# A change to a kernel

A Trainium2 kernel in Tile. Each change is traced through the code before it is run; then its result is given, and at the end why.

## The inputs

From the reference program:

~~~python
D_MODEL = 2048
BATCH = 1
SEQ = 256
DEPTH = 1
D_SSM = 1024
SSM_GROUP = 16
N_SSM_GROUPS = D_SSM // SSM_GROUP
SSM_STATE = 64
DT_MIN = 1e-3
DT_MAX = 1e-1
N_HEADS = 8
HEAD_DIM = 128
D_ATT = N_HEADS * HEAD_DIM
Q_BLOCK = 128
N_BRANCHES = 2
D_IN_PROJ = D_SSM + 3 * D_ATT + N_BRANCHES * D_MODEL
N_EXPERT_GROUPS = 4
EXPERTS_PER_GROUP = 8
N_EXPERTS = N_EXPERT_GROUPS * EXPERTS_PER_GROUP
TOP_K_IN_GROUP = 2
D_FF_EXPERT = 512
EPS = 1e-6
kernel_name = "hybrid_s5_stickbreaking_hmoe_block"
~~~

The reference program's inputs, by name, type and shape:

~~~text
x: float32 [1, 256, 2048]
attn_norm_g: float32 [1, 2048]
w_in: float32 [1, 2048, 8192]
lambda_re: float32 [1, 64, 64]
lambda_im: float32 [1, 64, 64]
log_dt: float32 [1, 64]
ssm_b_re: float32 [1, 64, 64, 16]
ssm_b_im: float32 [1, 64, 64, 16]
ssm_c_re: float32 [1, 64, 16, 64]
ssm_c_im: float32 [1, 64, 16, 64]
ssm_d: float32 [1, 1024]
w_glu: float32 [1, 1024, 1024]
q_norm_g: float32 [1, 128]
k_norm_g: float32 [1, 128]
w_branch_ssm: float32 [1, 1024, 2048]
w_branch_att: float32 [1, 1024, 2048]
w_out: float32 [1, 2048, 2048]
ffn_norm_g: float32 [1, 2048]
router_group_w: float32 [1, 2048, 4]
router_group_b: float32 [1, 4]
router_expert_w: float32 [1, 2048, 32]
router_expert_b: float32 [1, 32]
expert_w_gate: float32 [1, 32, 2048, 512]
expert_w_up: float32 [1, 32, 2048, 512]
expert_w_down: float32 [1, 32, 512, 2048]
~~~

## The kernel

This version passes the check below.

~~~python
import math
from contextlib import ExitStack
import concourse.bass as bass
import concourse.tile as tile
from concourse import mybir
from concourse._compat import with_exitstack
from concourse.masks import make_identity
F32 = mybir.dt.float32
F32R = mybir.dt.float32r
I32 = mybir.dt.int32
AF = mybir.ActivationFunctionType
OP = mybir.AluOpType
AX = mybir.AxisListType
PSUM = bass.MemoryType.PSUM
P = 128
T = 256
D = 2048
EPS = 1e-6
NE = 32
CAP = 32
BIG = 1.0e4
NEG = -1.0e30
MAGIC = 12582912.0
@with_exitstack
def hybrid_block(ctx, tc, A, out):
    nc = tc.nc
    vec, act, pe, sp, pool = nc.vector, nc.scalar, nc.tensor, nc.sync, nc.gpsimd
    U = [ctx.enter_context(tc.tile_pool(name=f"u{i}", bufs=1)) for i in range(10)]
    def unit(i, shape, dt, name):
        return U[i].tile(shape, dt, name=name, tag="u")
    def slot(h, shape, dt, name):
        return U[6].tile(shape, dt, name=name, tag=f"h{h}")
    cp = ctx.enter_context(tc.tile_pool(name="cp", bufs=1))
    wctx = ExitStack()
    wp = wctx.enter_context(tc.tile_pool(name="wp", bufs=3))
    pacc = ctx.enter_context(tc.tile_pool(name="pacc", bufs=4, space=PSUM))
    pbg = ctx.enter_context(tc.tile_pool(name="pbg", bufs=2, space=PSUM))
    ctx.enter_context(tc.manual_schedule())
    def acc_tile(name="acc"):
        return pacc.tile([P, 512], F32, name=name, tag="acc")
    def bg_tile(k):
        return pbg.tile([P, 512], F32, name="bg" + "ab"[k], tag="bg" + "ab"[k])
    blocks = []
    def add_block(src, nk, begin, mm, fin):
        blocks.append((src, nk, begin, mm, fin))
    subs = []
    raw_t, hl_t = {}, {}
    def dma(i):
        if i >= len(subs):
            return
        src, s = subs[i][:2]
        raw_t[i] = wp.tile([P, 2, 512], F32, name="raw", tag="raw")
        sp.dma_start(raw_t[i], src[:, 2 * s:2 * s + 2, :])
    def split(i):
        if i >= len(subs):
            return
        raw = raw_t.pop(i)
        h = wp.tile([P, 2, 512], F32R, name="wh", tag="wh")
        l = wp.tile([P, 2, 512], F32R, name="wl", tag="wl")
        act.copy(h, raw)
        vec.tensor_tensor(l, raw, h, op=OP.subtract)
        hl_t[i] = (h, l)
    xh = unit(0, [P, 16, T], F32R, "xh")
    xl = unit(1, [P, 16, T], F32R, "xl")
    xT = unit(4, [P, 16, T], F32, "xT")
    g1 = cp.tile([P, 16], F32, name="g1")
    small = cp.tile([P, 3, 32], F32, name="lamdt")
    dsk = cp.tile([P, 8], F32, name="dsk")
    qkg = cp.tile([P, 2], F32, name="qkg")
    g2 = cp.tile([P, 16], F32, name="g2")
    wrg = cp.tile([P, 16, 36], F32, name="wrg")
    rbias = cp.tile([P, 36], F32, name="rbias")
    ident = cp.tile([P, P], F32, name="ident")
    make_identity(nc, ident)
    ones = cp.tile([P, P], F32, name="ones")
    pool.memset(ones, 1.0)
    uge = cp.tile([P, P], F32, name="uge")
    pool.affine_select(out=uge, in_=ones, pattern=[[-1, P]], compare_op=OP.is_ge, fill=0.0,
                       base=0, channel_multiplier=1)
    ult = cp.tile([P, P], F32, name="ult")
    pool.affine_select(out=ult, in_=ones, pattern=[[1, P]], compare_op=OP.is_gt, fill=0.0,
                       base=0, channel_multiplier=-1)
    nmask = cp.tile([P, P], F32, name="nmask")
    pool.memset(nmask, 0.0)
    pool.affine_select(out=nmask, in_=nmask, pattern=[[1, P]], compare_op=OP.is_gt, fill=NEG,
                       base=0, channel_multiplier=-1)
    iota = cp.tile([P, 32], F32, name="iota")
    pool.iota(iota, pattern=[[1, 32]], base=0, channel_multiplier=0, allow_small_or_imprecise_dtypes=True)
    iotan = cp.tile([P, 32], F32, name="iotan")
    vec.tensor_scalar(iotan, iota, -BIG, None, op0=OP.add)
    desc = cp.tile([P, 8], F32, name="desc")
    vec.tensor_scalar(desc, iota[:, 0:8], -1.0, 8.0, op0=OP.mult, op1=OP.add)
    def rsqrt(y, v, t):
        act.activation(t, v, AF.Sqrt)
        vec.reciprocal(y, t)
        vec.tensor_tensor(t, y, y, op=OP.mult)
        vec.tensor_tensor(t, t, v, op=OP.mult)
        vec.tensor_scalar(t, t, -0.5, 1.5, op0=OP.mult, op1=OP.add)
        vec.tensor_tensor(y, y, t, op=OP.mult)
    rstd = cp.tile([P, 2], F32, name="rstd")
    rstdB = cp.tile([P, T], F32, name="rstdB")
    uy = unit(2, [P, 2, 8, T], F32, "uy")
    uT, yT = uy[:, 0], uy[:, 1]
    prog = {"step": 0}
    def b_orient(src, nk, lh, ll, fin, flag=None):
        st = {}
        def begin():
            if flag:
                need(flag)
            st["a"] = [acc_tile() for _ in range(2)]
        def mm(s, h, l):
            for kk in range(2):
                k = 2 * s + kk
                for t in range(2):
                    a = st["a"][t]
                    tt = slice(t * P, t * P + P)
                    pe.matmul(a, lh(k)[:, tt], h[:, kk], start=(k == 0), stop=False)
                    pe.matmul(a, lh(k)[:, tt], l[:, kk], start=False, stop=False)
                    pe.matmul(a, ll(k)[:, tt], h[:, kk], start=False, stop=(k == nk - 1))
        add_block(src, nk, begin, mm, lambda: fin(st["a"]))
    def a_orient(src, nk, rh, rl, fin, banks, flag=None):
        st = {}
        def begin():
            if flag:
                need(flag)
            st["a"] = banks()
        def mm(s, h, l):
            for kk in range(2):
                k = 2 * s + kk
                for m in range(4):
                    a = st["a"][m][:, 0:T]
                    mc = slice(m * P, m * P + P)
                    pe.matmul(a, h[:, kk, mc], rh(k), start=(k == 0), stop=False)
                    pe.matmul(a, h[:, kk, mc], rl(k), start=False, stop=False)
                    pe.matmul(a, l[:, kk, mc], rh(k), start=False, stop=(k == nk - 1))
        add_block(src, nk, begin, mm, lambda: fin(st["a"]))
    acc4 = lambda: [acc_tile() for _ in range(4)]
    bg4 = lambda: [bg_tile(0), bg_tile(0), bg_tile(1), bg_tile(1)]
    def u_fin(n):
        def f(a):
            for m in range(4):
                vec.tensor_tensor(uT[:, 4 * n + m, :], a[m][:, 0:T], rstdB, op=OP.mult)
            if n == 1:
                prog["u"] = True
        return f
    for n in range(2):
        a_orient(A["win"][n], 16, lambda k: xh[:, k], lambda k: xl[:, k], u_fin(n), bg4 if n == 0 else acc4)
    S = {}
    def qkv_fin(which, half):
        def f(a):
            if which == 0 and half == 0:
                S["vq"] = unit(9, [P, 4, 1024], F32, "vq")
                S["qk"] = unit(3, [P, 2, 2, 1024], F32, "qk")
            if which == 2 and half == 0:
                S["v"] = S["vq"][:, 0:2]
            for t in range(2):
                dst = (S["v"][:, t] if which == 2 else S["qk"][:, which, t])[:, 512 * half:512 * half + 512]
                act.activation(dst, a[t], AF.Copy, scale=rstd[:, t:t + 1])
            prog[("qkv", which, half)] = True
        return f
    for which in range(3):
        for half in range(2):
            b_orient(A["win"][2 + 2 * which + half], 16, lambda k: xh[:, k], lambda k: xl[:, k], qkv_fin(which, half))
    def gate_fin(which, n):
        def f(a):
            if n == 0:
                need("qkT" if which == 1 else "att")
                S["gate", which] = unit(3 if which == 1 else 4, [P, 2, D], F32, f"gate{which}")
            for t in range(2):
                act.activation(S["gate", which][:, t, 512 * n:512 * n + 512], a[t], AF.Sigmoid,
                               scale=rstd[:, t:t + 1])
        return f
    for n in range(4):
        b_orient(A["win"][12 + n], 16, lambda k: xh[:, k], lambda k: xl[:, k], gate_fin(1, n))
    YA = {}
    def att_fin(n):
        def f(a):
            c = slice(512 * n, 512 * n + 512)
            for t in range(2):
                g = S["gate", 1][:, t, c]
                vec.tensor_tensor(g, a[t], g, op=OP.mult)
        return f
    for n in range(4):
        b_orient(A["wba"][n], 8, lambda k: YA[k][0], lambda k: YA[k][1], att_fin(n), "att")
    for n in range(4):
        b_orient(A["win"][8 + n], 16, lambda k: xh[:, k], lambda k: xl[:, k], gate_fin(0, n))
    def glu_fin(n):
        def f(a):
            if n == 0:
                ys = unit(7, [P, 2, 8, T], F32R, "ys")
                S["ys"] = (ys[:, 0], ys[:, 1])
            for m in range(4):
                b = 4 * n + m
                act.activation(uT[:, b], a[m][:, 0:T], AF.Sigmoid)
                vec.tensor_tensor(uT[:, b], uT[:, b], yT[:, b], op=OP.mult)
                act.copy(S["ys"][0][:, b], uT[:, b])
                vec.tensor_tensor(S["ys"][1][:, b], uT[:, b], S["ys"][0][:, b], op=OP.subtract)
        return f
    for n in range(2):
        a_orient(A["wglu"][n], 8, lambda k: S["z"][0][:, k], lambda k: S["z"][1][:, k], glu_fin(n), acc4, "z")
    def ssm_fin(n):
        def f(a):
            c = slice(512 * n, 512 * n + 512)
            if n == 0:
                S["mh"] = unit(0, [P, 16, T], F32R, "mh")
                S["ml"] = unit(1, [P, 16, T], F32R, "ml")
            for t in range(2):
                g = S["gate", 0][:, t, c]
                m = S["gate", 1][:, t, c]
                vec.tensor_tensor(g, a[t], g, op=OP.mult)
                vec.tensor_tensor(m, m, g, op=OP.add)
            for t in range(2):
                later(1, lambda t=t: merge_tr(n, t))
        return f
    def merge_tr(n, t):
        ps = bg_tile(t)
        for i in range(4):
            k = 4 * n + i
            pe.transpose(ps[:, P * i:P * i + P], S["gate", 1][:, t, P * k:P * k + P], ident)
        tt = slice(P * t, P * t + P)
        pv = ps.rearrange("p (i c) -> p i c", i=4)
        act.copy(S["mh"][:, 4 * n:4 * n + 4, tt], pv)
        vec.tensor_tensor(S["ml"][:, 4 * n:4 * n + 4, tt], pv, S["mh"][:, 4 * n:4 * n + 4, tt], op=OP.subtract)
    for n in range(4):
        b_orient(A["wbs"][n], 8, lambda k: S["ys"][0][:, k], lambda k: S["ys"][1][:, k], ssm_fin(n))
    ssq = cp.tile([P, 2, 4], F32, name="ssq")
    def out_fin(n):
        def f(a):
            c = slice(512 * n, 512 * n + 512)
            x2 = S["x2"]
            if n == 0:
                xt2 = unit(2, [P, 4, 4, T], F32, "xt2")
                S["xt2"] = [xt2[:, i] for i in range(4)]
                S["lg"] = [bg_tile(1), bg_tile(1)]
            for t in range(2):
                vec.tensor_tensor(x2[:, t, c], x2[:, t, c], a[t], op=OP.add)
            for t in range(2):
                later(1, lambda t=t: x2_tr(n, t))
            for t in range(2):
                later(2, lambda t=t: route_mm(n, t))
        return f
    def x2_tr(n, t):
        ps = bg_tile(0)
        for i in range(4):
            k = 4 * n + i
            pe.transpose(ps[:, P * i:P * i + P], S["x2"][:, t, P * k:P * k + P], ident)
        act.copy(S["xt2"][n][:, :, P * t:P * t + P], ps.rearrange("p (i c) -> p i c", i=4))
        junk = slot(n, [P, 512], F32, "junk")
        act.activation(junk, S["x2"][:, t, 512 * n:512 * n + 512], AF.Square, accum_out=ssq[:, t, n:n + 1])
    def route_mm(n, t):
        for i in range(4):
            k = 4 * n + i
            pe.matmul(S["lg"][t][:, 0:36], S["xt2"][n][:, i, P * t:P * t + P], wrg[:, k], start=(k == 0), stop=(k == 15))
    for n in range(4):
        b_orient(A["wout"][n], 16, lambda k: S["mh"][:, k], lambda k: S["ml"][:, k], out_fin(n))
    for bi, (src, nk, begin, mm, fin) in enumerate(blocks):
        for s in range(nk // 2):
            subs.append((src, s, nk, begin, mm, fin))
    def x_prep(c):
        ks = slice(4 * c, 4 * c + 4)
        for k in range(4 * c, 4 * c + 4):
            vec.tensor_scalar(xT[:, k], xT[:, k], g1[:, k:k + 1], None, op0=OP.mult)
        act.copy(xh[:, ks], xT[:, ks])
        vec.tensor_tensor(xl[:, ks], xT[:, ks], xh[:, ks], op=OP.subtract)
    sp.dma_start(g1, A["g1"])
    sp.dma_start(xT[:, 0:4], A["xT"][:, 0:4])
    dma(0)
    dma(1)
    for c in range(1, 4):
        sp.dma_start(xT[:, 4 * c:4 * c + 4], A["xT"][:, 4 * c:4 * c + 4])
        if c == 1:
            dma(2)
    x_prep(0)
    split(0)
    dma(3)
    split(1)
    dma(4)
    BC = unit(8, [P, 8, 32, 16], F32, "BC")
    xtok = unit(3, [P, 2, D], F32, "xtok")
    def side_loads():
        pool.dma_start(small, A["lamdt"])
        pool.dma_start(BC[:, 0:4], A["bc"])
        for t in range(2):
            pool.dma_start(xtok[:, t], A["x"][t])
        pool.dma_start(dsk, A["ssm_d"])
        pool.dma_start(qkg, A["qkg"])
        pool.dma_start(g2, A["g2"])
        pool.dma_start(wrg, A["wr"])
        pool.dma_start(rbias, A["rb"])
    rtmp = cp.tile([P, 3, 2], F32, name="rtmp")
    def init_stats():
        side_loads()
        for _ in range(3):
            yield 0
        for t in range(2):
            act.activation(xtok[:, t], xtok[:, t], AF.Square, accum_out=rtmp[:, 0, t:t + 1])
        vec.tensor_scalar(rtmp[:, 1], rtmp[:, 0], 1.0 / D, EPS, op0=OP.mult, op1=OP.add)
        rsqrt(rstd, rtmp[:, 1], rtmp[:, 2])
        yield 2.0
        ps = bg_rst = acc_tile("rsb")
        for t in range(2):
            pe.transpose(ps[:, P * t:P * t + P], rstd[:, t:t + 1].to_broadcast([P, P]), ident)
        vec.tensor_copy(rstdB, ps[:, 0:T])
        yield 0.5
        vec.tensor_tensor(wrg, wrg, g2[:, :, None].to_broadcast([P, 16, 36]), op=OP.mult)
        vec.tensor_scalar(qkg[:, 0:1], qkg[:, 0:1], float(P) ** -0.5, None, op0=OP.mult)
        yield 0.8
    coef = [cp.tile([P, 2, 2, 16], F32, name=f"coef{h}") for h in range(2)]
    prod = [cp.tile([P, 2, 2, 16], F32, name=f"prod{h}") for h in range(2)]
    def ssm():
        sm = unit(7, [P, 40, 32], F32, "sm")
        smi = cp.tile([P, 32], I32, name="smi")
        cnt = [0]
        def new():
            cnt[0] += 1
            return sm[:, cnt[0] - 1]
        def tt(o, a, b, op):
            vec.tensor_tensor(o, a, b, op=op)
            return o
        def mul(a, b, o=None):
            return tt(new() if o is None else o, a, b, OP.mult)
        def dexp(x):
            xc, n, r, p = new(), new(), new(), new()
            vec.tensor_scalar(xc, x, -87.0, 88.0, op0=OP.max, op1=OP.min)
            vec.tensor_scalar(n, xc, 1.0 / math.log(2.0), MAGIC, op0=OP.mult, op1=OP.add)
            vec.tensor_scalar(n, n, -MAGIC, None, op0=OP.add)
            vec.scalar_tensor_tensor(r, n, -0.693359375, xc, op0=OP.mult, op1=OP.add)
            vec.scalar_tensor_tensor(r, n, 2.12194440e-4, r, op0=OP.mult, op1=OP.add)
            vec.tensor_scalar(p, r, 1.0 / 5040, None, op0=OP.mult)
            for c in (1.0 / 720, 1.0 / 120, 1.0 / 24, 1.0 / 6, 0.5, 1.0):
                vec.scalar_tensor_tensor(p, p, c, r, op0=OP.add, op1=OP.mult)
            vec.tensor_scalar(p, p, 1.0, None, op0=OP.add)
            vec.tensor_scalar(n, n, 127.0, 8388608.0, op0=OP.add, op1=OP.mult)
            vec.tensor_copy(smi, n)
            return mul(p, smi.bitcast(F32))
        lr, li, ldt = small[:, 0], small[:, 1], small[:, 2]
        dt = dexp(ldt)
        yield 2.5
        mag = dexp(mul(lr, dt))
        yield 2.5
        th, n, r, sn, sh = mul(li, dt), new(), new(), new(), new()
        vec.tensor_scalar(n, th, 1.0 / (2 * math.pi), MAGIC, op0=OP.mult, op1=OP.add)
        vec.tensor_scalar(n, n, -MAGIC, None, op0=OP.add)
        vec.scalar_tensor_tensor(r, n, -6.28125, th, op0=OP.mult, op1=OP.add)
        vec.scalar_tensor_tensor(r, n, -(2 * math.pi - 6.28125), r, op0=OP.mult, op1=OP.add)
        vec.tensor_scalar(r, r, 3.1415925, -3.1415925, op0=OP.min, op1=OP.max)
        act.activation(sn, r, AF.Sin)
        act.activation(sh, r, AF.Sin, scale=0.5)
        cs = mul(sh, sh)
        vec.tensor_scalar(cs, cs, -2.0, 1.0, op0=OP.mult, op1=OP.add)
        ar, ai = mul(mag, cs), mul(mag, sn)
        yield 2.5
        den, t = mul(lr, lr), mul(li, li)
        tt(den, den, t, OP.add)
        vec.reciprocal(den, den)
        nr = new()
        vec.tensor_scalar(nr, ar, -1.0, None, op0=OP.add)
        cr, ci, t2 = mul(nr, lr), mul(ai, lr), new()
        tt(cr, cr, mul(ai, li, t), OP.add)
        tt(ci, ci, mul(nr, li, t2), OP.subtract)
        mul(cr, den, cr)
        mul(ci, den, ci)
        a2r, a2i = mul(ar, ar), mul(ar, ai)
        tt(a2r, a2r, mul(ai, ai, t), OP.subtract)
        vec.tensor_scalar(a2i, a2i, 2.0, None, op0=OP.mult)
        for h in range(2):
            hs = slice(16 * h, 16 * h + 16)
            vec.tensor_copy(coef[h][:, 0, 0], a2r[:, hs])
            vec.tensor_copy(coef[h][:, 0, 1], a2i[:, hs])
            vec.tensor_scalar(coef[h][:, 1, 0], a2i[:, hs], -1.0, None, op0=OP.mult)
            vec.tensor_copy(coef[h][:, 1, 1], a2r[:, hs])
        yield 3.5
        def bc(a):
            return a[:, :, None].to_broadcast([P, 32, 16])
        bre, bim, t1, t2 = (BC[:, 4 + i] for i in range(4))
        BBD = unit(9, [P, 4, 32, 32], F32, "BBD")
        CBD = unit(5, [P, 4, 32, 32], F32, "CBD")
        pool.memset(BBD.rearrange("p a b c -> p (a b c)"), 0.0)
        pool.memset(CBD.rearrange("p a b c -> p (a b c)"), 0.0)
        def diag(X, s, g):
            return X[64 * g:64 * g + 64, s, :, 16 * g:16 * g + 16]
        def part(a, g):
            return a[64 * g:64 * g + 64]
        Br, Bi, Cr, Ci = (BC[:, i] for i in range(4))
        tt(t1, Br, bc(cr), OP.mult)
        tt(t2, Bi, bc(ci), OP.mult)
        tt(bre, t1, t2, OP.subtract)
        yield 1.8
        tt(t1, Bi, bc(cr), OP.mult)
        tt(t2, Br, bc(ci), OP.mult)
        tt(bim, t1, t2, OP.add)
        for g in range(2):
            act.copy(diag(BBD, 0, g), part(bre, g))
            act.copy(diag(BBD, 1, g), part(bim, g))
        yield 1.8
        for (s, x0, x1, op) in ((2, bre, bim, OP.subtract), (3, bim, bre, OP.add)):
            tt(t1, x0, bc(ar), OP.mult)
            tt(t2, x1, bc(ai), OP.mult)
            for g in range(2):
                tt(diag(BBD, s, g), part(t1, g), part(t2, g), op)
            yield 2.4
        for g in range(2):
            act.copy(diag(CBD, 0, g), part(Cr, g))
            act.mul(diag(CBD, 1, g), part(Ci, g), -1.0)
        tt(t1, Cr, bc(ar), OP.mult)
        tt(t2, Ci, bc(ai), OP.mult)
        for g in range(2):
            tt(diag(CBD, 2, g), part(t1, g), part(t2, g), OP.subtract)
        yield 2.4
        tt(t1, Cr, bc(ai), OP.mult)
        tt(t2, Ci, bc(ar), OP.mult)
        for g in range(2):
            vec.scalar_tensor_tensor(diag(CBD, 3, g), part(t1, g), -1.0, part(t2, g), op0=OP.mult, op1=OP.subtract)
        yield 2.4
        yield 0
        BT = unit(4, [P, 8, 4, P], F32, "BT")
        for b in range(8):
            ps = bg_tile(1)
            for s in range(4):
                pe.transpose(ps[:, P * s:P * s + P], BBD[:, s, 4 * b:4 * b + 4, :].rearrange("p a c -> p (a c)"), ident)
            act.copy(BT[:, b], ps.rearrange("p (s c) -> p s c", s=4))
            yield 0.7
        CB = cp.tile([P, 8, 32], F32, name="CB")
        ps = bg_tile(1)
        for b in range(8):
            for j in range(4):
                for s in range(2):
                    pe.matmul(ps[32 * j:32 * j + 32, 32 * b:32 * b + 32], BBD[:, s, 4 * b + j], CBD[:, s, 4 * b + j],
                              start=(s == 0), stop=(s == 1), tile_position=(0, 32 * j))
            if b % 4 == 3:
                yield 1.0
        act.copy(CB, ps[:, 0:T].rearrange("p (b c) -> p b c", b=8))
        while "u" not in prog:
            yield 0
        yield 0
        Vs = [unit(7 + h, [P, P, 2, 16], F32, f"Vs{h}") for h in range(2)]
        for b in range(8):
            tiles = [bg_tile(0), bg_tile(0), bg_tile(1), bg_tile(1)]
            for ri in range(2):
                for (s, par) in ((2 + ri, 0), (ri, 1)):
                    for j in range(4):
                        js = slice(32 * j, 32 * j + 32)
                        pe.matmul(tiles[j][:, P * ri:P * ri + P], BT[js, b, s], uT[js, b, par::2],
                                  start=(par == 0), stop=(par == 1), tile_position=(32 * j, 0))
            for j in range(4):
                src = tiles[j][:, 0:T].rearrange("p (r c) -> p c r", r=2)
                dst = Vs[b // 4][:, :, :, 4 * (b % 4) + j]
                act.copy(dst, src)
            yield 0
        for c in range(1, P):
            for h in range(2):
                X = Vs[h]
                vec.tensor_tensor(prod[h], X[:, c - 1][:, :, None, :].to_broadcast([P, 2, 2, 16]), coef[h], op=OP.mult)
            for h in range(2):
                vec.tensor_tensor(Vs[h][:, c], Vs[h][:, c], prod[h][:, 0], op=OP.add)
            for h in range(2):
                vec.tensor_tensor(Vs[h][:, c], Vs[h][:, c], prod[h][:, 1], op=OP.add)
            yield 0.69
        yield 0
        for b in range(8):
            ps = bg_tile(0)
            X = Vs[b // 4]
            for par in (1, 0):
                for si in range(3 if par == 0 else 2):
                    for j in range(4):
                        js = slice(32 * j, 32 * j + 32)
                        i = 4 * (b % 4) + j
                        if par == 1:
                            pe.matmul(ps[js, P:2 * P], CBD[:, si, 4 * b + j], X[:, :, si, i],
                                      start=(si == 0), stop=(si == 1), tile_position=(0, 32 * j))
                        elif si == 0:
                            pe.matmul(ps[js, 0:P], CB[js, b], uT[js, b, 0::2], start=True, stop=False,
                                      tile_position=(32 * j, 32 * j))
                        else:
                            pe.matmul(ps[js, 1:P], CBD[:, 1 + si, 4 * b + j], X[:, 0:P - 1, si - 1, i],
                                      start=False, stop=(si == 2), tile_position=(0, 32 * j))
            pt = lambda a: a.rearrange("p (c t) -> p t c", t=2)
            vec.scalar_tensor_tensor(pt(yT[:, b]), pt(uT[:, b]), dsk[:, b:b + 1],
                                     ps[:, 0:T].rearrange("p (t c) -> p t c", t=2), op0=OP.mult, op1=OP.add)
            yield 0.4
        prog["y"] = True
        zz = unit(5, [P, 2, 8, T], F32R, "zz")
        S["z"] = (zz[:, 0], zz[:, 1])
        c0 = math.sqrt(2.0 / math.pi) * 0.044715
        for b in range(0, 8, 2):
            y, w = yT[:, b:b + 2], uT[:, b:b + 2]
            act.activation(w, y, AF.Square)
            vec.scalar_tensor_tensor(w, w, 1.0 / 0.044715, y, op0=OP.add, op1=OP.mult)
            act.activation(w, w, AF.Tanh, scale=c0)
            vec.tensor_scalar(y, y, 0.5, None, op0=OP.mult)
            vec.scalar_tensor_tensor(y, w, 1.0, y, op0=OP.add, op1=OP.mult)
            act.copy(S["z"][0][:, b:b + 2], y)
            vec.tensor_tensor(S["z"][1][:, b:b + 2], y, S["z"][0][:, b:b + 2], op=OP.subtract)
            yield 2.0
        prog["z"] = True
    hst = cp.tile([P, 3, 2, 2, 8], F32, name="hst")
    def attention():
        while ("qkv", 1, 1) not in prog:
            yield 0
        yield 0
        qk = S["qk"]
        for a in range(2):
            for t in range(2):
                sq = S["vq"][:, 2 + t].rearrange("p (h d) -> p h d", h=8)
                act.activation(S["vq"][:, 2 + t], qk[:, a, t], AF.Square)
                vec.tensor_reduce(hst[:, 0, a, t], sq, axis=AX.X, op=OP.add)
                yield 1.1
        vec.tensor_scalar(hst[:, 0], hst[:, 0], 1.0 / P, EPS, op0=OP.mult, op1=OP.add)
        rsqrt(hst[:, 1], hst[:, 0], hst[:, 2])
        yield 1.5
        yield 0
        for a in range(2):
            for t in range(2):
                q3 = qk[:, a, t].rearrange("p (h d) -> p h d", h=8)
                vec.tensor_tensor(q3, q3, hst[:, 1, a, t][:, :, None].to_broadcast([P, 8, P]), op=OP.mult)
                yield 1.1
        yield 0
        QT = [slot(h, [P, 2, T], F32, f"qkT{h}") for h in range(8)]
        for h in range(8):
            ps = bg_tile(1)
            for a in range(2):
                for t in range(2):
                    pe.transpose(ps[:, T * a + P * t:T * a + P * t + P], qk[:, a, t, P * h:P * h + P], ident)
            for a in range(2):
                act.activation(QT[h][:, a], ps[:, T * a:T * a + T], AF.Copy, scale=qkg[:, a:a + 1])
            yield 0.6
        prog["qkT"] = True
        while ("qkv", 2, 1) not in prog:
            yield 0
        v = S["v"]
        AT = unit(4, [P, 3, 2, 512], F32, "AT")
        for h0 in range(0, 8, 2):
            z, e, s = AT[:, 0], AT[:, 1, :, 0:384], AT[:, 2, :, 0:384]
            for i in range(2):
                h = h0 + i
                ps = bg_tile(1)
                pe.matmul(ps[:, 0:T], QT[h][:, 1, 0:P], QT[h][:, 0], start=True, stop=True)
                pe.matmul(ps[:, T:T + P], QT[h][:, 1, P:T], QT[h][:, 0, P:T], start=True, stop=True)
                act.copy(z[:, i, P:T], ps[:, P:T])
                vec.tensor_tensor(z[:, i].rearrange("p (a b) -> p a b", a=2)[:, :, 0:P],
                                  ps.rearrange("p (a b) -> p a b", a=2)[:, :, 0:P],
                                  nmask[:, None, :].to_broadcast([P, 2, P]), op=OP.add)
                yield 0.5
            zz = z[:, :, 0:384]
            act.activation(e, zz, AF.Abs)
            act.activation(e, e, AF.Exp, scale=-1.0)
            act.activation(e, e, AF.Ln, bias=1.0)
            yield 0.8
            vec.scalar_tensor_tensor(s, zz, 0.0, e, op0=OP.max, op1=OP.add)
            yield 1.0
            yield 0
            for i in range(2):
                ps = bg_tile(0)
                pe.matmul(ps[:, 0:T], uge, s[:, i, 0:T], start=True, stop=False)
                pe.matmul(ps[:, P:T], ones, s[:, i, T:384], start=False, stop=True)
                pe.matmul(ps[:, T:384], uge, s[:, i, T:384], start=True, stop=True)
                vec.tensor_tensor(zz[:, i], zz[:, i], ps[:, 0:384], op=OP.subtract)
                yield 0.6
            act.activation(e, zz, AF.Exp)
            yield 0
            yield 0
            ps = bg_tile(1)
            for i in range(2):
                h = h0 + i
                vs = slice(P * h, P * h + P)
                pe.matmul(ps[:, T * i:T * i + T], v[:, 0, vs], e[:, i, 0:T], start=True, stop=False)
                pe.matmul(ps[:, T * i + P:T * i + T], v[:, 1, vs], e[:, i, T:384], start=False, stop=True)
            for i in range(2):
                h = h0 + i
                y = slot(h, [P, 2, T], F32R, f"ya{h}")
                act.copy(y[:, 0], ps[:, T * i:T * i + T])
                vec.tensor_tensor(y[:, 1], ps[:, T * i:T * i + T], y[:, 0], op=OP.subtract)
                YA[h] = (y[:, 0], y[:, 1])
            yield 0.8
        prog["att"] = True
    ring = [U[i] for i in (8, 5, 7, 4, 3, 1)]
    pieces = [(e, i) for e in range(NE) for i in range(6)]
    ptile = {}
    nextp = [0]
    def load_piece():
        n = nextp[0]
        if n >= len(pieces):
            return
        e, i = pieces[n]
        tl = ring[n % len(ring)].tile([P, 4, 1024], F32, name="ew", tag="u")
        if i < 4:
            sp.dma_start(tl, A["wgu"][e][:, 4 * i:4 * i + 4, :])
        else:
            sp.dma_start(tl, A["wd"][e][:, 4 * (i - 4):4 * (i - 4) + 4, :])
        ptile[e, i] = tl
        nextp[0] += 1
    gens = [init_stats(), attention(), ssm()]
    pend = []
    def later(d, f):
        pend.append((prog["step"] + d, f))
    def run_pend():
        k = 0
        while k < len(pend):
            if pend[k][0] <= prog["step"]:
                pend.pop(k)[1]()
            else:
                k += 1
    def need(flag):
        while flag not in prog:
            assert gens
            for g in list(gens):
                if next(g, None) is None:
                    gens.remove(g)
    credit = 0.0
    nsub = len(subs)
    first_out = nsub - 32
    for i in range(nsub):
        prog["step"] = i
        src, s, nk, begin, mm, fin = subs[i]
        if i in (1, 3, 5):
            x_prep((i + 1) // 2)
        split(i + 2)
        dma(i + 5)
        if s == 0:
            begin()
        h, l = hl_t.pop(i)
        mm(s, h, l)
        run_pend()
        if s == nk // 2 - 1:
            fin()
        credit = min(credit + 1.45, 1.45)
        for g in list(gens):
            while credit > 0:
                c = next(g, None)
                if c is None:
                    gens.remove(g)
                    break
                if c == 0:
                    break
                credit -= c
        if i == first_out - 24:
            S["x2"] = unit(9, [P, 2, D], F32, "x2")
            for t in range(2):
                sp.dma_start(S["x2"][:, t], A["x"][t])
        if i >= first_out + 2 and i % 5 == 0 and nextp[0] < 5:
            load_piece()
    while pend:
        prog["step"] += 1
        run_pend()
    x2 = S["x2"]
    wctx.close()
    rt = ctx.enter_context(tc.tile_pool(name="rt", bufs=1, reuse_waits="tile"))
    w2 = ctx.enter_context(tc.tile_pool(name="w2", bufs=1, reuse_waits="tile"))
    ring.append(w2)
    r2 = cp.tile([P, 4, 2], F32, name="r2")
    vec.tensor_reduce(r2[:, 0], ssq, axis=AX.X, op=OP.add)
    vec.tensor_scalar(r2[:, 1], r2[:, 0], 1.0 / D, EPS, op0=OP.mult, op1=OP.add)
    rsqrt(r2[:, 2], r2[:, 1], r2[:, 3])
    rs2 = r2[:, 2]
    lg = rt.tile([P, 2, 36], F32, name="lgs")
    for t in range(2):
        vec.scalar_tensor_tensor(lg[:, t], S["lg"][t][:, 0:36], rs2[:, t:t + 1], rbias, op0=OP.mult, op1=OP.add)
    R1 = rt.tile([P, 12, 2], F32, name="R1")
    R4 = rt.tile([P, 3, 2, 4], F32, name="R4")
    R8 = rt.tile([P, 6, 2, 8], F32, name="R8")
    R32 = rt.tile([P, 5, 2, 4, 8], F32, name="R32")
    def bcl(a, n):
        return a[:, :, None].to_broadcast([P, 2, n])
    def first_max(oh, x, m, tmp, one, n):
        vec.tensor_reduce(m, x, axis=AX.X, op=OP.max)
        vec.tensor_tensor(tmp, x, bcl(m, n), op=OP.is_equal)
        vec.tensor_tensor(tmp, tmp, desc[:, None, 8 - n:8].to_broadcast([P, 2, n]), op=OP.mult)
        vec.tensor_reduce(one, tmp, axis=AX.X, op=OP.max)
        vec.tensor_tensor(oh, tmp, bcl(one, n), op=OP.is_equal)
    gl = lg[:, :, 0:4]
    oh_g = R4[:, 0]
    first_max(oh_g, gl, R1[:, 0], R4[:, 1], R1[:, 1], 4)
    vec.tensor_tensor(R4[:, 2], gl, bcl(R1[:, 0], 4), op=OP.subtract)
    act.activation(R4[:, 2], R4[:, 2], AF.Exp)
    el4 = lg[:, :, 4:36].rearrange("p t (g e) -> p t g e", g=4)
    ohb = oh_g[:, :, :, None].to_broadcast([P, 2, 4, 8])
    vec.tensor_tensor(R32[:, 0], el4, ohb, op=OP.mult)
    el = R8[:, 0]
    vec.tensor_reduce(el, R32[:, 0].rearrange("p t g e -> p t e g"), axis=AX.X, op=OP.add)
    oh1, oh2 = R8[:, 1], R8[:, 2]
    first_max(oh1, el, R1[:, 2], R8[:, 3], R1[:, 3], 8)
    vec.scalar_tensor_tensor(el, oh1, NEG, el, op0=OP.mult, op1=OP.add)
    first_max(oh2, el, R1[:, 4], R8[:, 3], R1[:, 5], 8)
    vec.tensor_tensor(R8[:, 4], oh1, oh2, op=OP.add)
    vec.tensor_tensor(R32[:, 1], ohb, R8[:, 4][:, :, None, :].to_broadcast([P, 2, 4, 8]), op=OP.mult)
    vec.tensor_tensor(R1[:, 6], R1[:, 4], R1[:, 2], op=OP.subtract)
    act.activation(R1[:, 6], R1[:, 6], AF.Exp)
    M = R32[:, 1].rearrange("p t g e -> p t (g e)")
    rk = bg_tile(1)
    pe.matmul(rk[:, 0:32], ult, M[:, 0], start=True, stop=True)
    pe.matmul(rk[:, 32:64], ult, M[:, 1], start=True, stop=False)
    pe.matmul(rk[:, 32:64], ones, M[:, 0], start=False, stop=True)
    pe.matmul(rk[:, 64:96], ones, M[:, 0], start=True, stop=False)
    pe.matmul(rk[:, 64:96], ones, M[:, 1], start=False, stop=True)
    vec.tensor_reduce(R1[:, 7], R4[:, 2], axis=AX.X, op=OP.add)
    vec.tensor_reduce(R1[:, 8], R4[:, 2], axis=AX.X, op=OP.max)
    vec.tensor_scalar(R1[:, 9], R1[:, 6], 1.0, None, op0=OP.add)
    vec.tensor_tensor(R1[:, 9], R1[:, 9], R1[:, 7], op=OP.mult)
    vec.reciprocal(R1[:, 9], R1[:, 9])
    vec.tensor_tensor(R1[:, 9], R1[:, 9], R1[:, 8], op=OP.mult)
    vec.tensor_tensor(R1[:, 10], R1[:, 9], R1[:, 6], op=OP.mult)
    vec.tensor_tensor(oh1, oh1, bcl(R1[:, 9], 8), op=OP.mult)
    vec.tensor_tensor(oh2, oh2, bcl(R1[:, 10], 8), op=OP.mult)
    vec.tensor_tensor(R8[:, 5], oh1, oh2, op=OP.add)
    vec.tensor_tensor(R32[:, 2], ohb, R8[:, 5][:, :, None, :].to_broadcast([P, 2, 4, 8]), op=OP.mult)
    G = R32[:, 2].rearrange("p t g e -> p t (g e)")
    rank = rk[:, 0:64].rearrange("p (t e) -> p t e", t=2)
    slotv = R32[:, 3].rearrange("p t g e -> p t (g e)")
    vec.scalar_tensor_tensor(slotv, M, -BIG, rank, op0=OP.mult, op1=OP.add)
    Go = R32[:, 4].rearrange("p t g e -> p t (g e)")
    vec.scalar_tensor_tensor(Go, rank, float(CAP), G, op0=OP.is_ge, op1=OP.mult)
    OV = rt.tile([P, 3, 32], F32, name="OV")
    vec.tensor_scalar(OV[:, 0], rk[:, 64:96], float(CAP), None, op0=OP.is_gt)
    vec.tensor_copy(OV[:, 1], OV[:, 0])
    sh = 1
    while sh < 32:
        vec.tensor_copy(OV[:, 2], OV[:, 1])
        vec.tensor_tensor(OV[:, 1, sh:], OV[:, 2, sh:], OV[:, 2, :32 - sh], op=OP.add)
        sh *= 2
    ovn = rt.tile([P, 1], F32, name="ovn")
    vec.tensor_copy(ovn, OV[:, 1, 31:32])
    vec.tensor_tensor(OV[:, 1], OV[:, 1], OV[:, 0], op=OP.mult)
    OL = rt.tile([1, 32, 32], F32, name="OL")
    one_row = lambda a: a[0:1, None, :].to_broadcast([1, 32, 32])
    io1 = rt.tile([1, 32], F32, name="io1")
    vec.tensor_scalar(io1, iota[0:1], 1.0, None, op0=OP.add)
    vec.tensor_tensor(OL, one_row(OV[:, 1]), io1[:, :, None].to_broadcast([1, 32, 32]), op=OP.is_equal)
    vec.tensor_tensor(OL, OL, one_row(iota), op=OP.mult)
    olf = rt.tile([1, 33], F32, name="olf")
    vec.tensor_reduce(olf[:, 1:33], OL, axis=AX.X, op=OP.add)
    vec.tensor_copy(olf[:, 0:1], ovn[0:1])
    oli = rt.tile([1, 33], I32, name="oli")
    vec.tensor_copy(oli, olf)
    accv = unit(0, [P, 2, D], F32, "accv")
    XB = unit(2, [P, 2, 16, P], F32, "XB")
    XE = [None, None]
    SC = [None, None]
    def gather(q):
        EQ = slot(0, [P, 2, 4, 32], F32, "EQ")
        SL = slot(1, [P, 2, P], F32, "SL")
        es = slice(4 * q, 4 * q + 4)
        vec.tensor_tensor(EQ, slotv[:, :, es][:, :, :, None].to_broadcast([P, 2, 4, 32]),
                          iotan[:, None, None, :].to_broadcast([P, 2, 4, 32]), op=OP.is_equal)
        EQf = EQ.rearrange("p t e c -> p t (e c)")
        for t in range(2):
            vec.tensor_scalar(SL[:, t], EQf[:, t], rs2[:, t:t + 1], None, op0=OP.mult)
        vec.tensor_tensor(EQ, EQ, G[:, :, es][:, :, :, None].to_broadcast([P, 2, 4, 32]), op=OP.mult)
        X = XB[:, q % 2]
        for k4 in range(4):
            ps = bg_tile(0)
            for i in range(4):
                k = 4 * k4 + i
                for t in range(2):
                    pe.matmul(ps[:, P * i:P * i + P], x2[:, t, P * k:P * k + P], SL[:, t], start=(t == 0), stop=(t == 1))
            vec.tensor_tensor(X[:, 4 * k4:4 * k4 + 4], ps.rearrange("p (i c) -> p i c", i=4),
                              g2[:, 4 * k4:4 * k4 + 4, None].to_broadcast([P, 4, P]), op=OP.mult)
        ps = bg_tile(1)
        for t in range(2):
            pe.transpose(ps[:, P * t:P * t + P], EQf[:, t], ident)
        sc = slot(2 + q % 2, [P, T], F32, "sc")
        act.copy(sc, ps[:, 0:T])
        XE[q % 2], SC[q % 2] = X, sc
    Y4 = [None]
    def expert(e):
        q, i = divmod(e, 4)
        X = XE[q % 2]
        gu = acc_tile()
        for k in range(16):
            w = ptile[e, k // 4]
            for j in range(4):
                pe.matmul(gu[32 * j:32 * j + 32, 0:T], X[:, k, 32 * i:32 * i + 32], w[:, k % 4, T * j:T * j + T],
                          start=(k == 0), stop=(k == 15), tile_position=(0, 32 * j))
            if k % 4 == 3:
                load_piece()
        sg = slot(4 + e % 2, [P, P], F32, "sg")
        act.activation(sg, gu[:, 0:P], AF.Silu)
        vec.tensor_tensor(sg, sg, gu[:, P:T], op=OP.mult)
        ht = bg_tile(1)
        pe.transpose(ht[:, 0:P], sg, ident)
        hT = slot(6 + e % 2, [P, P], F32, "hT")
        act.copy(hT, ht[:, 0:P])
        dn = acc_tile()
        for j in range(4):
            w = ptile[e, 4 + j // 2].rearrange("p a b -> p (a b)").rearrange("p (j c) -> p j c", j=2)
            for c in range(4):
                pe.matmul(dn[32 * c:32 * c + 32, :], hT[:, 32 * j:32 * j + 32], w[:, j % 2, 512 * c:512 * c + 512],
                          start=(j == 0), stop=(j == 3), tile_position=(0, 32 * c))
            if j % 2 == 1:
                load_piece()
        if i == 0:
            Y4[0] = rt.tile([P, D], F32, name="Y4")
        for c in range(4):
            dst, srcp = Y4[0][32 * i:32 * i + 32, 512 * c:512 * c + 512], dn[32 * c:32 * c + 32, :]
            if c % 2:
                vec.tensor_copy(dst, srcp)
            else:
                act.copy(dst, srcp)
    def scatter(q):
        for t in range(2):
            for n in range(4):
                ps = acc_tile()
                pe.matmul(ps, SC[q % 2][:, P * t:P * t + P], Y4[0][:, 512 * n:512 * n + 512], start=True, stop=True)
                c = slice(512 * n, 512 * n + 512)
                vec.tensor_tensor(accv[:, t, c], (x2 if q == 0 else accv)[:, t, c], ps, op=OP.add)
    while nextp[0] < len(ring):
        load_piece()
    gather(0)
    for e in range(NE):
        expert(e)
        if e % 4 == 2 and e < NE - 4:
            gather(e // 4 + 1)
        if e % 4 == 3:
            scatter(e // 4)
    XO = unit(3, [P, 16, T], F32, "XO")
    WO = [unit(u, [P, 4, 1024], F32, f"WO{u}") for u in (4, 5, 7, 2)]
    hO = unit(8, [P, 2, 512], F32, "hO")
    hOT = unit(1, [P, 4, T], F32, "hOT")
    novr = nc.values_load(oli[0:1, 0:1], min_val=0, max_val=15)
    with tc.For_i(0, novr) as it:
        er = nc.values_load(oli[0:1, bass.ds(it + 1, 1)], min_val=0, max_val=NE - 1)
        gp = [acc_tile() for _ in range(4)]
        for k4 in range(4):
            sp.dma_start(WO[k4], A["wgu"][bass.ds(er, 1), :, 4 * k4:4 * k4 + 4, :].rearrange("a p k c -> p (a k) c"))
            for t in range(2):
                ps = bg_tile(0)
                for i in range(4):
                    k = 4 * k4 + i
                    pe.transpose(ps[:, P * i:P * i + P], x2[:, t, P * k:P * k + P], ident)
                vec.tensor_tensor(XO[:, 4 * k4:4 * k4 + 4, P * t:P * t + P], ps.rearrange("p (i c) -> p i c", i=4),
                                  g2[:, 4 * k4:4 * k4 + 4, None].to_broadcast([P, 4, P]), op=OP.mult)
            for i in range(4):
                k = 4 * k4 + i
                for t in range(2):
                    for hf in range(2):
                        pe.matmul(gp[2 * t + hf], XO[:, k, P * t:P * t + P], WO[k4][:, i, 512 * hf:512 * hf + 512],
                                  start=(k == 0), stop=(k == 15))
        for t in range(2):
            for hf in range(2):
                g4 = gp[2 * t + hf].rearrange("p (j s c) -> p j s c", j=2, s=2)
                h4 = hO[:, t, T * hf:T * hf + T].rearrange("p (j c) -> p j c", j=2)
                act.activation(h4, g4[:, :, 0], AF.Silu, scale=rs2[:, t:t + 1])
                vec.scalar_tensor_tensor(h4, g4[:, :, 1], rs2[:, t:t + 1], h4, op0=OP.mult, op1=OP.mult)
            ps = bg_tile(1)
            for j in range(4):
                pe.transpose(ps[:, P * j:P * j + P], hO[:, t, P * j:P * j + P], ident)
            vec.tensor_copy(hOT[:, :, P * t:P * t + P], ps.rearrange("p (j c) -> p j c", j=4))
        for j2 in range(2):
            sp.dma_start(WO[j2], A["wd"][bass.ds(er, 1), :, 4 * j2:4 * j2 + 4, :].rearrange("a p k c -> p (a k) c"))
        for t in range(2):
            for n in range(4):
                ps = acc_tile()
                for j in range(4):
                    w = WO[j // 2].rearrange("p a b -> p (a b)").rearrange("p (j c) -> p j c", j=2)
                    pe.matmul(ps, hOT[:, j, P * t:P * t + P], w[:, j % 2, 512 * n:512 * n + 512],
                              start=(j == 0), stop=(j == 3))
                c = slice(512 * n, 512 * n + 512)
                vec.scalar_tensor_tensor(accv[:, t, c], ps, Go[:, t, bass.ds(er, 1)], accv[:, t, c],
                                         op0=OP.mult, op1=OP.add)
    for t in range(2):
        sp.dma_start(out[t], accv[:, t])
def _layout(inputs):
    import numpy as np
    g = {k: np.asarray(v) for k, v in inputs.items()}
    c = np.ascontiguousarray
    def tiles(w):
        k, n = w.shape
        return c(w.reshape(k // P, P, n // 512, 512).transpose(2, 1, 0, 3))
    def pair(a):
        return a.reshape(32, 2, 64, -1).transpose(1, 2, 0, 3).reshape(P, 32, -1)
    x = g["x"].reshape(T, D)
    out = {
        "x": c(x.reshape(2, P, D)),
        "xT": c(x.T.reshape(16, P, T).transpose(1, 0, 2)),
        "g1": c(g["attn_norm_g"].reshape(16, P).T),
        "win": tiles(g["w_in"][0]),
        "lamdt": c(np.stack([pair(g["lambda_re"][0])[..., 0], pair(g["lambda_im"][0])[..., 0],
                             pair(np.repeat(g["log_dt"][0][:, None], 64, 1))[..., 0]], 1)),
        "bc": c(np.stack([pair(g["ssm_b_re"][0]), pair(g["ssm_b_im"][0]),
                          pair(g["ssm_c_re"][0].transpose(0, 2, 1)), pair(g["ssm_c_im"][0].transpose(0, 2, 1))], 1)),
        "ssm_d": c(g["ssm_d"].reshape(8, P).T),
        "qkg": c(np.stack([g["q_norm_g"][0], g["k_norm_g"][0]], 1)),
        "wglu": tiles(g["w_glu"][0]),
        "wbs": tiles(g["w_branch_ssm"][0]),
        "wba": tiles(g["w_branch_att"][0]),
        "wout": tiles(g["w_out"][0]),
        "g2": c(g["ffn_norm_g"].reshape(16, P).T),
        "wr": c(np.concatenate([g["router_group_w"][0], g["router_expert_w"][0]], 1).reshape(16, P, 36).transpose(1, 0, 2)),
        "rb": c(np.broadcast_to(np.concatenate([g["router_group_b"][0], g["router_expert_b"][0]])[None], (P, 36))),
        "wgu": c(np.stack([g["expert_w_gate"][0].reshape(NE, 16, P, 4, P), g["expert_w_up"][0].reshape(NE, 16, P, 4, P)], 4)
                 .transpose(0, 2, 1, 3, 4, 5).reshape(NE, P, 16, 1024)),
        "wd": c(g["expert_w_down"][0].reshape(NE, 4, P, D).transpose(0, 2, 1, 3).reshape(NE, P, 8, 1024)),
    }
    return out
def kernel(**inputs):
    import concourse.bacc as _bacc
    import concourse.tile as _tile
    from concourse.bass_utils import run_bass_kernel_spmd as _run
    arrays = _layout(inputs)
    nc = _bacc.Bacc("TRN2", target_bir_lowering=False, num_devices=1)
    aps = {n: nc.dram_tensor(n, a.shape, mybir.dt.from_np(a.dtype), kind="ExternalInput").ap() for n, a in arrays.items()}
    out = nc.dram_tensor("out", (2, P, D), F32, kind="ExternalOutput").ap()
    with _tile.TileContext(nc) as tc:
        hybrid_block(tc, aps, out)
    r = _run(nc, [arrays], core_ids=[0])
    return r.results[0]["out"].reshape(1, T, D)
~~~

## The check

Each version is built for the chip and then run in the instruction-level simulator with its race detector on. The run must end, and the outputs must be finite and agree with the reference within bounds. A version can fail by a data race, a semaphore race, a deadlock, NaN or inf, wrong values, a read of memory that it has not written, or a refusal by the build. The simulator fills memory that was never written with NaN and refuses most reads of bytes that still belong to an earlier tile. Tile gives a tile its slot at its first write; tiles of one tag take their slots in the order in which the code first writes them, while other ready work may be reordered; a deadlock over slots is found when the kernel is built.

## Change 1, to the kernel above

~~~diff
--- before.py
+++ after.py
@@ -21,10 +21,44 @@
 BIG = 1.0e4
 NEG = -1.0e30
 MAGIC = 12582912.0
+class Meter:
+    def __init__(self, eng, load, key):
+        self.eng, self.load, self.key = eng, load, key
+    def __getattr__(self, name):
+        f = getattr(self.eng, name)
+        def call(out, *args, **kw):
+            n = 1
+            for d in out.shape[1:]:
+                n *= d
+            if self.key == "vec":
+                fast = name in ("tensor_scalar", "tensor_copy")
+                size = n
+                if name == "tensor_reduce":
+                    size = 1
+                    for d in args[0].shape[1:]:
+                        size *= d
+                t = 0.065 + size * (0.00055 if fast else 0.00105)
+            elif self.key == "act":
+                t = 0.1 + n * 0.00085
+            elif name == "transpose":
+                t = 0.11
+            elif args[1].dtype == F32R:
+                t = max(n, 256) / 2400.0
+            else:
+                t = 4 * n / 2400.0 * (out.shape[0] / 128.0)
+                if out.shape[0] == P and n <= 256:
+                    t += 0.107
+            self.load[self.key] += t
+            return f(out, *args, **kw)
+        return call
 @with_exitstack
 def hybrid_block(ctx, tc, A, out):
     nc = tc.nc
-    vec, act, pe, sp, pool = nc.vector, nc.scalar, nc.tensor, nc.sync, nc.gpsimd
+    load = {"vec": 0.0, "act": 0.0, "pe": 0.0}
+    vec = Meter(nc.vector, load, "vec")
+    act = Meter(nc.scalar, load, "act")
+    pe = Meter(nc.tensor, load, "pe")
+    sp, pool = nc.sync, nc.gpsimd
     U = [ctx.enter_context(tc.tile_pool(name=f"u{i}", bufs=1)) for i in range(10)]
     def unit(i, shape, dt, name):
         return U[i].tile(shape, dt, name=name, tag="u")
@@ -144,7 +178,7 @@
                 prog["u"] = True
         return f
     for n in range(2):
-        a_orient(A["win"][n], 16, lambda k: xh[:, k], lambda k: xl[:, k], u_fin(n), bg4 if n == 0 else acc4)
+        a_orient(A["win"][n], 16, lambda k: xh[:, k], lambda k: xl[:, k], u_fin(n), acc4 if n == 0 else bg4, "rsb" if n else None)
     S = {}
     def qkv_fin(which, half):
         def f(a):
@@ -278,10 +312,7 @@
     BC = unit(8, [P, 8, 32, 16], F32, "BC")
     xtok = unit(3, [P, 2, D], F32, "xtok")
     def side_loads():
-        pool.dma_start(small, A["lamdt"])
         pool.dma_start(BC[:, 0:4], A["bc"])
-        for t in range(2):
-            pool.dma_start(xtok[:, t], A["x"][t])
         pool.dma_start(dsk, A["ssm_d"])
         pool.dma_start(qkg, A["qkg"])
         pool.dma_start(g2, A["g2"])
@@ -289,18 +320,25 @@
         pool.dma_start(rbias, A["rb"])
     rtmp = cp.tile([P, 3, 2], F32, name="rtmp")
     def init_stats():
+        pool.dma_start(small, A["lamdt"])
+        pool.dma_start(xtok[:, 0], A["x"][0])
+        yield 0
+        yield 0
+        pool.dma_start(xtok[:, 1], A["x"][1])
+        yield 0
+        yield 0
         side_loads()
-        for _ in range(3):
-            yield 0
+        yield 0
         for t in range(2):
             act.activation(xtok[:, t], xtok[:, t], AF.Square, accum_out=rtmp[:, 0, t:t + 1])
         vec.tensor_scalar(rtmp[:, 1], rtmp[:, 0], 1.0 / D, EPS, op0=OP.mult, op1=OP.add)
         rsqrt(rstd, rtmp[:, 1], rtmp[:, 2])
         yield 2.0
-        ps = bg_rst = acc_tile("rsb")
+        ps = bg_tile(0)
         for t in range(2):
             pe.transpose(ps[:, P * t:P * t + P], rstd[:, t:t + 1].to_broadcast([P, P]), ident)
         vec.tensor_copy(rstdB, ps[:, 0:T])
+        prog["rsb"] = True
         yield 0.5
         vec.tensor_tensor(wrg, wrg, g2[:, :, None].to_broadcast([P, 16, 36]), op=OP.mult)
         vec.tensor_scalar(qkg[:, 0:1], qkg[:, 0:1], float(P) ** -0.5, None, op0=OP.mult)
@@ -606,7 +644,8 @@
             for g in list(gens):
                 if next(g, None) is None:
                     gens.remove(g)
-    credit = 0.0
+    SLACK = 2.0
+    load["vec"] = load["act"] = load["pe"] = 0.0
     nsub = len(subs)
     first_out = nsub - 32
     for i in range(nsub):
@@ -623,16 +662,18 @@
         run_pend()
         if s == nk // 2 - 1:
             fin()
-        credit = min(credit + 1.45, 1.45)
-        for g in list(gens):
-            while credit > 0:
-                c = next(g, None)
-                if c is None:
-                    gens.remove(g)
-                    break
-                if c == 0:
-                    break
-                credit -= c
+        idle = set()
+        while len(idle) < len(gens):
+            g = next(g for g in gens if g not in idle)
+            if load["vec"] > load["pe"] + SLACK or load["act"] > load["pe"] + SLACK:
+                break
+            c = next(g, None)
+            if c is None:
+                gens.remove(g)
+            elif c == 0:
+                idle.add(g)
+        load["vec"] = max(load["vec"], load["pe"] - SLACK)
+        load["act"] = max(load["act"], load["pe"] - SLACK)
         if i == first_out - 24:
             S["x2"] = unit(9, [P, 2, D], F32, "x2")
             for t in range(2):
~~~

### Trace

1. The diff, hunk by hunk.
   - `Meter` wraps the vector, scalar and tensor engines and adds an estimated time to `load[...]` per call. It touches no buffer.
   - The two u-projection blocks swap PSUM: block 0 takes `acc4` (4 slots of tag acc), and block 1 takes `bg4` (bga and bgb) with flag "rsb".
   - `side_loads` loses the loads of `small` and `xtok`.
   - `init_stats` issues those loads itself, gains yields, takes its broadcast bank from `bg_tile(0)`, and sets `prog["rsb"]`.
   - The loop replaces `credit` with the measured loads, `SLACK = 2.0` and an `idle` set.

2. Meter legality. Every vec, act and pe call passes the output positionally, so `call(out, *args)` binds. `tensor_reduce` reads `args[0].shape`, which is its input. `pe.matmul` reads `args[1].dtype`, always a slice of a tile. `pool` keeps the raw engine, so `out=uge` by keyword is untouched. `make_identity(nc, ident)` uses `nc`. The wrapper itself closes cleanly.

3. PSUM slots. acc has 4 slots and block 0 takes all four in subs 0 to 7. The rstd broadcast moves to bga, which has 2 slots, and its reader `vec.tensor_copy(rstdB, ps[:, 0:T])` follows at once. Block 1 takes two bga and two bgb slots, and each is read in its `fin`. The generators' next bg user is the BT loop or the attention transposes. The bank total stays 4 + 2 + 2 = 8.

4. Who writes `rstdB` before its first reader? The reader is `u_fin(0)`: `vec.tensor_tensor(uT[:, 4 * n + m, :], a[m][:, 0:T], rstdB, op=OP.mult)`. With nk = 16, block 0 covers subs 0 to 7, so `fin()` runs at i = 7, before that trip's generator loop. The only writer is in `init_stats`. The flag reaches only n = 1 (`"rsb" if n else None`), whose `begin` runs at i = 8. Nothing forces the writer ahead of i = 7, so the pacing loop has to do it.

5. How many trips does `init_stats` need? Its yields of 0 come after x[0], once more, after x[1], once more, and after `side_loads()`. Each marks it idle for the trip. The squares and the broadcast can therefore come no earlier than its sixth serviced trip. Trips 0 to 6 give seven chances, so at most one may be missed.

6. Costs per trip.
   - PE: 2 kk × 4 m × 3 matmuls × 256/2400 = 2.56.
   - Vector, from `split`: 0.065 + 1024 × 0.00105 = 1.140.
   - Vector, from `x_prep` at i = 1, 3, 5: 4 × (0.065 + 256 × 0.00055) + 1.140 = 1.963.
   - One 32-wide vector op costs 0.0986, or 0.0826 when fast.

7. Trip i = 0. pe = 2.56, vec = 1.14, and the limit is 4.56. `init_stats` yields 0 and `attention` yields 0. `ssm` then runs the first `dexp`: 9 slow and 7 fast ops, 1.465, so vec = 2.61. That is under the limit, so the second follows with one extra mul, 1.564, and vec = 4.17. Still under the limit, the sine segment adds 6 × 0.0986 + 4 × 0.0826 = 0.92, and vec = 5.09. The loop breaks.

8. Trip i = 1. pe = 5.12, limit 7.12. vec = 5.09 + 1.14 + 1.96 = 8.19. The test `load["vec"] > load["pe"] + SLACK` is reached before any `next(g, None)`, so the loop breaks and `init_stats` is not serviced. One miss.

9. Trip i = 2. pe = 7.68, limit 9.68, vec = 9.33. `init_stats` takes its second step. `ssm` runs the coefficient segment: 16 slow ops 1.58, two fast 0.165, eight 16-wide ones 0.59, about 2.33. vec = 11.67, then a break.

10. Trip i = 3: limit 12.24, vec = 11.67 + 3.10 = 14.77, break. Second miss, already too many. Trip i = 4: limit 14.8, vec 15.91, break. Trip i = 5: limit 17.36, vec 19.01, break. Trip i = 6: limit 19.92, vec 20.15, break. The last is close, but a serviced trip 6 would only be the third step. The clamp `max(load["vec"], load["pe"] - SLACK)` never lowers vec, so it does not help.

11. At i = 7, `init_stats` has made two steps, so x[1] is not even requested. `fin()` emits the multiply by `rstdB`, whose bytes nothing has written. Could dependency tracking wait for the later write? The write is emitted after the read, so it is ordered as a write after that read and the read cannot receive it. `need("rsb")` at i = 8 comes too late for uT blocks 0 to 3.

12. A second place: `BC`. At i = 7 vec = 20.15 + 1.14 + 4 × 0.334 = 22.63 against 22.48, so the loop breaks again. At i = 8, `need("rsb")` gives each generator one step per round. Round 1 takes `init_stats` to x[1] and `ssm` into `tt(t1, Br, bc(cr), OP.mult)`, while `side_loads()`, which loads `BC[:, 0:4]`, is emitted in round 3. The old code emitted it in the first step, before any ssm segment. This is another read before its write.

13. `small` is loaded in `init_stats`' first step, ahead of ssm's `dexp(ldt)`, so that one holds. The old three-yield delay and credit pacing had kept the broadcast ahead of its reader. Here only the load test decides.

14. Weighing. The read of `rstdB` at i = 7 is fixed at trace time by arithmetic on shapes, not by engine timing, and it is emitted before the `BC` read. Never-written SBUF is refused or reads NaN in the simulator. The forecast is a read of memory never written, with `rstdB` first and `BC` second. A builder refusal of the unwritten tile is the lesser possibility.

Verdict before the run: it reads memory that it has not written, or goes out of bounds (chance of passing: 4 in 100).

### Result

The version read memory that it had not written, or went out of bounds.

~~~text
RuntimeError: Attempt to read data for sbuf tensor rstdB_132 (id: 25) accessed memory that's uninitialized
~~~

## Trying a fix

Steps 4 to 11 found this fault: the uninitialized tensor rstdB_132 is `rstdB`, read by `u_fin(0)` at i = 7 before `init_stats` writes it. The reader must require flag "rsb". Step 12's `BC` load also has to move into the first `init_stats` step, because `need` advances `ssm` too.

~~~diff
--- before.py
+++ after.py
@@ -173,4 +173,5 @@
     def u_fin(n):
         def f(a):
+            need("rsb")
             for m in range(4):
                 vec.tensor_tensor(uT[:, 4 * n + m, :], a[m][:, 0:T], rstdB, op=OP.mult)
@@ -313,5 +314,4 @@
     xtok = unit(3, [P, 2, D], F32, "xtok")
     def side_loads():
-        pool.dma_start(BC[:, 0:4], A["bc"])
         pool.dma_start(dsk, A["ssm_d"])
         pool.dma_start(qkg, A["qkg"])
@@ -323,4 +323,5 @@
         pool.dma_start(small, A["lamdt"])
         pool.dma_start(xtok[:, 0], A["x"][0])
+        pool.dma_start(BC[:, 0:4], A["bc"])
         yield 0
         yield 0
~~~

`need("rsb")` emits the broadcast before the read, while both bga slots are free. `BC` is loaded before any `ssm` step. The risk is `ssm`, advanced five steps, reaching the `BT` transposes while block 1 holds both bgb slots. Those steps add about 10.9 to vec, so the load test should hold `ssm` back past i = 15. Later deadlines on unit 9 and the bg slots have margin. Chance of passing: 85 in 100.

The patched version passed the check.

The run confirms that the patched version passes; it was not run on a chip. The patch cures both orders of emission, although the `BC` hunk was not tested alone. It keeps the meters and the swapped banks. It gives up part of the staggered loading, since `BC` is queued before x[1]. `need` advances `ssm` past the load test at i = 7; the flag on block 1 would have done the same at i = 8 in change 1. The flag "rsb" on block 1 is now redundant.

## Why change 1 failed

The deciding rule is in the code: instructions are emitted in the order the Python runs, so a write traced later cannot feed an earlier read. In the original kernel the credit counter let the broadcast out at i = 6, when credit stood at 0.65, one trip before the reader.

A chip would be harmed too: `uT` blocks 0 to 3 would be scaled by whatever bytes lay there (not run).

The trace in hindsight. Steps 4 and 5, then 7 to 11, decided it: reader at i = 7, flag only on block 1, two generator steps made. Their sums hold when recounted. The result settles the doubt in step 14 over a builder refusal: the read was reported on uninitialized memory. The second fault, `BC` read in `ssm` before `side_loads()`, was not reached by the failing run, though the emission order in step 12 holds. The patched version does not have it: the load stands in the first step of `init_stats`, which is taken before any step of `ssm`.

To carry over. When generator pacing changes from a fixed count to a load test, take each tile that a generator writes and a block or another generator reads, and check that a flag forces the write first; otherwise count the serviced trips up to the first reader.
